# Two-layer network with gated recurrence, convolution, attention and squared-ReLU MLP blocks

A Trainium2 kernel in raw Bass, and a series of changes to it. Each change is traced through the code, then its result is given.

Each engine has its own instruction list and one semaphore that counts those of its instructions issued with `inc`; every such call returns a token, and later calls name the tokens they must wait for. Most weights stream by DMA through five `RAW` buffers. Most of them are split by ScalarE and VectorE into a high and a low `F32R` part in six `WH`/`WL` pairs, while the products in `XR_WHOLE` read `RAW` directly. The first block multiplies the scaled input `XG` by the `xr` weights, applies a four-tap convolution in `xr_evac` and `taps`, forms gates with small matmuls, and runs a linear recurrence with `tensor_tensor_scan`. `Ring` and `Buf` hand out PSUM banks and scratch tiles, and `done` records the tokens that the next user of a buffer waits for.

## The inputs

The reference program's inputs, by name, type and shape:

~~~text
x: float32 [1, 256, 1024]
norm_mix_g: float32 [2, 1024]
norm_mlp_g: float32 [2, 1024]
final_norm_g: float32 [1024]
rec_w_in: float32 [1, 1024, 2048]
rec_conv_w: float32 [1, 4, 1024]
rec_conv_b: float32 [1, 1024]
rec_w_a: float32 [1, 4, 256, 256]
rec_b_a: float32 [1, 1024]
rec_w_x: float32 [1, 4, 256, 256]
rec_b_x: float32 [1, 1024]
rec_lambda: float32 [1, 1024]
rec_w_out: float32 [1, 1024, 1024]
att_w_in: float32 [1, 1024, 1736]
att_kv_norm_g: float32 [1, 128]
att_w_uk: float32 [1, 16, 64, 128]
att_w_uv: float32 [1, 16, 128, 64]
att_w_o: float32 [1, 1024, 1024]
rel_bias: float32 [32, 16]
mlp_w_up: float32 [2, 1024, 4096]
mlp_w_down: float32 [2, 4096, 1024]
c_2: float32 [1, 1024]
ctx_2: float32 [1, 256, 1024]
c_ctx_2: float32 [1024]
norm_g_2: float32 [1, 1024]
w_ada_2: float32 [1, 1024, 3072]
b_ada_2: float32 [1, 3072]
w_in_2: float32 [1, 1024, 8704]
q_norm_g_2: float32 [1, 64]
k_norm_g_2: float32 [1, 64]
rpb_2: float32 [1, 8, 15, 31]
conv_short_w_2: float32 [1, 3, 512]
conv_conf_w_2: float32 [1, 31, 512]
conv_conf_b_2: float32 [1, 512]
ln_conf_g_2: float32 [1, 512]
ln_conf_b_2: float32 [1, 512]
w_out_a_2: float32 [1, 512, 1024]
w_out_b_2: float32 [1, 512, 1024]
w_out_c_2: float32 [1, 512, 1024]
w_o_2: float32 [1, 1024, 1024]
~~~

## The kernel

This version passes the check below. Parts that the changes do not touch are left out, as marked.

~~~python
import math
import numpy as np
import concourse.bass as bass
from concourse import mybir
ACT = mybir.ActivationFunctionType
ALU = mybir.AluOpType
AX = mybir.AxisListType
F32 = mybir.dt.float32
F32R = mybir.dt.float32r
D = 1024
T = 256
EPS = 1e-6
FF = 4096
NEG = -1e30
NRAW = 5
NW = 6
AHEAD_H = 5
AHEAD_L = 4
XR_WHOLE = (0, 1, 4, 5, 6, 7)
VEC_COLS = (
    ("mix0", 8), ("mlp0", 8), ("mix1", 8), ("mlp1", 8), ("fin", 8),
    ("conv_w", 32), ("conv_b", 8), ("b_a", 8), ("b_x", 8), ("lam", 8),
    ("kvg", 1), ("g2", 8), ("b_ada", 24), ("qg", 1), ("kg", 1),
    ("short_w", 12), ("conf_w", 124), ("conf_b", 4), ("ln_g", 4), ("ln_b", 4),
)
CON_COLS = (("ident", 128), ("causal", 384), ("window", 64), ("sel", 2),
            ("i1024", 2), ("i128", 2), ("i512", 2), ("bucket", 384))
KEPT = 584
def columns(cols):
    at, n = {}, 0
    for name, c in cols:
        at[name] = (n, n + c)
        n += c
    return at, n
class Engine:
    def __init__(self, sem):
        self.sem, self.n, self.ops, self.known = sem, 0, [], {}
    def __call__(self, fn, *after, inc=True):
        waits = wanted(after, self.known)
        for sem, value, seen in waits:
            for s, v in seen.items():
                if self.known.get(s, 0) < v:
                    self.known[s] = v
        self.ops.append(([(s, v) for s, v, _ in waits], fn, inc))
        if not inc:
            return None
# ... lines 47 to 50 left out
    def play(self, engine):
        for waits, fn, inc in self.ops:
            for sem, value in waits:
                engine.wait_ge(sem, value)
            ins = fn(engine)
            if inc:
                ins.then_inc(self.sem, 1)
def wanted(after, known):
    best = {}
    todo = list(after)
    while todo:
        tok = todo.pop()
        if tok is None:
            continue
# ... lines 65 to 75 left out
class Ring:
    def __init__(self, items):
        self.items, self.i = [x if isinstance(x, Buf) else Buf(x) for x in items], -1
    def next(self):
        for _ in self.items:
            self.i = (self.i + 1) % len(self.items)
            b = self.items[self.i]
            if not b.busy:
                b.busy = True
                return b
        raise AssertionError("every buffer is in use")
    def held(self):
        return all(b.busy for b in self.items)
class Buf:
    def __init__(self, t):
        self.t, self.free, self.busy = t, (), False
    def done(self, *toks):
        self.free, self.busy = toks, False
# ... lines 94 to 96 left out
):
    semaphores = []
    def sem(name):
        semaphores.append(nc.alloc_semaphore(name))
        return semaphores[-1]
    PE, A, V, G = (Engine(sem(n)) for n in ("s_pe", "s_act", "s_dve", "s_pool"))
    SP = Engine(sem("s_sp"))
    VC, NVEC = columns(VEC_COLS)
    CC, NCON = columns(CON_COLS)
    top = [16512]
    END = 229344
    def place(name, shape, dt=F32, at=None):
        size = 4
        for s in shape[1:]:
            size *= s
        size = (size + 31) // 32 * 32
        if at is None:
            off = top[0]
            top[0] += size
        else:
            off = at[0]
            at[0] += size
        assert off + size <= END, (name, off + size - END)
        return nc.alloc_sbuf_tensor_at(name, list(shape), dt, offset=off)
    CON = place("sb_con", [128, KEPT])
    assert CC["bucket"][0] == KEPT
    VEC = place("sb_vec", [128, NVEC])
    RAW = [place(f"raw{i}", [128, 2048]) for i in range(NRAW)]
    WH = [place(f"wh{i}", [128, 1024], F32R) for i in range(NW)]
    WL = [place(f"wl{i}", [128, 1024], F32R) for i in range(NW)]
    X = place("x", [128, 8, 256])
    XH = place("xh", [128, 8, 256], F32R)
    XL = place("xl", [128, 8, 256], F32R)
    RS = place("rs", [128, 256])
    SQA = place("sqa", [128, 256])
    SQB = [place(f"sqb{i}", [128, 256]) for i in range(2)]
    SQX = place("sqx", [128, 256])
    TMP = Ring([place(f"tmp{i}", [128, 256]) for i in range(4)])
    NEGH = place("negh", [128, 32])
    TINY = place("tiny", [128, 64])
    ADA = place("ada", [128, 24])
    ADC = place("adc", [128, 16])
    SMALL = place("small", [128, 128])
    GX, GC, G0, LNH = (place(n, [128, 8]) for n in ("gx", "gc", "g0", "lnh"))
    HALF = top[0]
    top[0] += 16384
    ARENA = top[0]
    def vc(name, i=0, n=1):
        lo = VC[name][0] + i
        return VEC[:, lo:lo + n]
    def cc(name):
        return CON[:, CC[name][0]:CC[name][1]]
    ident = cc("ident")
    PSUM = [nc.alloc_psum_tensor(f"ps{i}", [128, 512], F32) for i in range(6)]
    PAIR = nc.alloc_psum_tensor("ps67", [128, 1024], F32)
    MAIN = Ring(PSUM[0:4])
    AUX = [Buf(p) for p in PSUM[4:6] + [PAIR[:, 0:512], PAIR[:, 512:1024]]]
    def act(out, in_, func, *after, scale=1.0, bias=0.0, accum=None):
        return A(lambda e: e.activation(out, in_, func, bias=bias, scale=scale, accum_out=accum), *after)
    def copy(out, in_, *after, scale=1.0):
        return A(lambda e: e.activation(out, in_, ACT.Copy, scale=scale), *after)
    def tt(out, a, b, op, *after, eng=V):
        return eng(lambda e: e.tensor_tensor(out, a, b, op=op), *after)
    def ts(out, a, s1, op0, *after, s2=None, op1=None, eng=V):
        if op1 is None:
            return eng(lambda e: e.tensor_scalar(out, a, s1, None, op0=op0), *after)
        return eng(lambda e: e.tensor_scalar(out, a, s1, s2, op0=op0, op1=op1), *after)
    def stt(out, a, s, b, op0, op1, *after, accum=None):
        return V(lambda e: e.scalar_tensor_tensor(out, a, s, b, op0=op0, op1=op1, accum_out=accum), *after)
    def mm(out, lhsT, rhs, *after, start=True, stop=True, inc=None):
        return PE(lambda e: e.matmul(out, lhsT, rhs, start=start, stop=stop), *after,
                  inc=stop if inc is None else inc)
    def transpose(out, in_, *after, inc=True):
        return PE(lambda e: e.matmul(out, in_, ident, is_transpose=True), *after, inc=inc)
    def f32(ap):
        return ap.bitcast(F32)
    dma_n = {}
    def dma(out, in_, s, *after, eng=SP):
        eng(lambda e: e.dma_start(out, in_).then_inc(s, 16), *after, inc=False)
        dma_n[s] = dma_n.get(s, 0) + 16
        return (s, dma_n[s], {**eng.known, s: dma_n[s]})
# ... lines 178 to 180 left out
    def pair(names, w, k0, c0, cols=256, nk=8):
        src = w[k0:k0 + nk * 128, c0:c0 + cols].rearrange("(k p) c -> p k c", p=128)
        n = nk * cols
        ci = len(chunks)
        chunks.append(([(slice(0, n), nk, src)], len(names)))
        for j, name in enumerate(names):
            def view(raw, j=j):
                return raw[:, 0:n].rearrange("p (k c) -> p k c", k=nk)[:, :, j * 128:(j + 1) * 128]
            uses.append((name, ci, view))
    def plan():
        for j in range(2):
            pair([f"xr{j}"], rec_w_in, 0, 1024 + j * 128, cols=128)
        for j in (5, 6, 7):
            pair([f"xr{2 * j - 8}", f"xr{2 * j - 7}"], rec_w_in, 0, j * 256)
        for j in range(4):
            pair([f"gate{2 * j}", f"gate{2 * j + 1}"], rec_w_in, 0, j * 256)
# ... lines 197 to 203 left out
        for j in range(2):
            src = w_in2[:, 1024 + j * 256:1280 + j * 256].rearrange("(k p) c -> p k c", p=128)
            chunks.append(([(slice(0, 2048), 8, src)], 2))
            for u in range(2):
                uses.append((f"v2.{j}.{u}", len(chunks) - 1, lambda raw, u=u: raw[:, u * 1024:(u + 1) * 1024]
                             .rearrange("p (k c) -> p k c", k=4)))
        for j in range(2):
# ... lines 211 to 220 left out
        for i, w in ((1, w_out_b), (0, w_out_a), (2, w_out_c)):
            for j in range(4):
                pair([f"m{i}.{2 * j}", f"m{i}.{2 * j + 1}"], w_in2, 0, 5632 + i * 1024 + j * 256)
                src = w[:, j * 256:(j + 1) * 256].rearrange("(k p) c -> p k c", p=128)
                chunks.append(([(slice(0, 1024), 4, src)], 1))
                uses.append((f"out{i}.{j}", len(chunks) - 1,
                             lambda raw: raw[:, 0:1024].rearrange("p (k c) -> p k c", k=4)))
        for j in range(4):
            pair([f"fo{2 * j}", f"fo{2 * j + 1}"], w_o2, 0, j * 256)
    def plan_mlp(l):
        for j in range(16):
            pair([f"up{l}.{2 * j}", f"up{l}.{2 * j + 1}"], mlp_up[l], 0, j * 256)
        for j in range(4):
            for k in range(4):
                pair([f"dn{l}.{2 * j}.{k}", f"dn{l}.{2 * j + 1}.{k}"], mlp_down[l], k * 1024, j * 256)
    def plan_att():
        src = att_w_in[:, 1536:1736].rearrange("(k p) c -> p k c", p=128)
        ci = len(chunks)
        chunks.append(([(slice(0, 1600), 8, src)], 2))
        def view(raw, lo, hi):
            return raw[:, 0:1600].rearrange("p (k c) -> p k c", k=8)[:, :, lo:hi]
        uses.append(("qi3", ci, lambda raw: view(raw, 0, 128)))
        uses.append(("kw", ci, lambda raw: view(raw, 128, 200)))
        pair(["c", "qi0"], att_w_in, 0, 1024)
        pair(["qi1", "qi2"], att_w_in, 0, 1280)
        ci = len(chunks)
        chunks.append(([(slice(0, 2048), 2, att_kv.rearrange("p (c k) -> p c k", c=2))], 2))
        for j, name in enumerate(("uk", "uv")):
            uses.append((name, ci, lambda raw, j=j: raw[:, j * 1024:(j + 1) * 1024].rearrange(
                "p (k c) -> p k c", k=8)))
        for j in range(4):
# ... lines 252 to 255 left out
    WHOLE = {f"xr{f}" for f in XR_WHOLE}
    split = [u for u in uses if u[0] not in WHOLE]
    whole = [u for u in uses if u[0] in WHOLE]
    class Stream:
        def __init__(self):
            self.loaded, self.highs, self.lows, self.taken = 0, 0, 0, 0
            self.tok = [None] * len(chunks)
            self.left = [c[1] for c in chunks]
            self.readers = [[] for _ in chunks]
            self.w = Ring(list(zip(WH, WL)))
            self.tiles = {}
        def load(self, limit=None):
            while self.loaded < (len(chunks) if limit is None else limit):
                c = self.loaded
                prev = c - NRAW
                if prev >= 0 and self.left[prev]:
                    return
                after = self.readers[prev] if prev >= 0 else ()
                s = s_raw[c % NRAW]
                for sl, nk, src in chunks[c][0]:
                    dst = RAW[c % NRAW][:, sl].rearrange("p (k c) -> p k c", k=nk)
                    self.tok[c] = dma(dst, src, s, after)
                self.loaded += 1
        def used(self, c, *toks):
            self.readers[c].extend(toks)
            self.left[c] -= 1
            self.load()
        def high(self):
            name, c, view = split[self.highs]
            assert c < self.loaded
            b = self.w.next()
            b.raw = view(RAW[c % NRAW])
            nk, cols = b.raw.shape[1], b.raw.shape[2]
            b.H, b.L = (x[:, 0:nk * cols].rearrange("p (k c) -> p k c", k=nk) for x in b.t)
            b.th = copy(b.H, b.raw, self.tok[c], b.free)
            self.tiles[self.highs] = b
            self.highs += 1
        def low(self):
            b = self.tiles[self.lows]
            b.tl = tt(b.L, b.raw, f32(b.H), ALU.subtract, b.th, b.free)
            self.used(split[self.lows][1], b.th, b.tl)
            self.lows += 1
        def take(self, name):
            i = self.taken
            assert split[i][0] == name, (split[i][0], name)
            ahead_h = min(AHEAD_H, 1 + i // 2)
            ahead_l = min(AHEAD_L, ahead_h)
            while self.highs < min(i + ahead_h + 1, len(split)):
                if self.highs > i and self.w.held():
                    break
                self.high()
                if self.lows < min(i + ahead_l + 1, self.highs - 1):
                    self.low()
            while self.lows < min(i + ahead_l + 1, self.highs):
                self.low()
            self.taken += 1
            return self.tiles.pop(i)
        def take_whole(self, name):
            n, c, view = whole.pop(0)
            assert n == name, (n, name)
            return view(RAW[c % NRAW]), self.tok[c], c
    s_in = sem("s_in")
    s_con = sem("s_con")
    s_x = [sem(f"s_x{i}") for i in range(4)]
    xv = xT.rearrange("(t p) n -> p t n", p=128)
    ws = Stream()
    ws.load(1)
    t_in = dma(VEC[:], vec[:], s_in)
    t_x = [dma(X[:, 2 * i:2 * i + 2], xv[:, 2 * i:2 * i + 2], s_x[i]) for i in range(4)]
    ws.load(3)
    t_con = dma(CON[:], con[:, 0:KEPT], s_con)
    ws.load(4)
    RIW = place("riw", [128, 4, 2, 2, 256], at=[HALF])
    s_ri = [sem(f"s_ri{n}") for n in range(4)]
    t_ri = []
    for n in range(4):
        for m, w in enumerate((rec_w_a, rec_w_x)):
            t = dma(RIW[:, n, m], w[n].rearrange("(j p) i -> p j i", p=128), s_ri[n])
        t_ri.append(t)
        if n == 1:
            ws.load(5)
    ws.load()
    t_negh = G(lambda e: e.memset(NEGH[:], -0.5))
    def tile_mm(out, w, xh, xl, xth, xtl, order=range(8), free=(), start=True, stop=True, keep=False, first=0):
        n = len(order)
        tok = None
        for i, k in enumerate(order):
            wi = first + i
            mm(out, w.H[:, wi], xh[:, k], w.th, xth[k], free, start=start and i == 0, stop=False)
# ... lines 345 to 350 left out
    VAR, RST = TINY[:, 0:2], TINY[:, 2:4]
    class Rms:
        def __init__(self, squared=False, dst=None):
            self.t_acc, self.t_last, self.phase, self.squared, self.dst = None, None, 0, squared, dst
            self.tok = self.tok2 = None
        def add(self, t, src, tok):
            if t == 0:
                self.t_acc = act(SQA[:], src, ACT.Square, tok, state["sqa"])
                return
            b = SQB[t % 2]
            ts_ = act(b[:], src, ACT.Square, tok, state["sqb"][t % 2])
            if t < 7:
                self.t_acc = tt(SQA[:], SQA[:], b[:], ALU.add, ts_, self.t_acc)
                state["sqb"][t % 2] = self.t_acc
            else:
                self.t_last = ts_
        def step(self):
            self.phase += 1
            if self.phase == 1:
                p = AUX[0]
                inv = cc("i1024")
                for b in range(2):
                    o = p.t[:, 2 * b:2 * b + 2]
                    mm(o, SQA[:, b * 128:(b + 1) * 128], inv, self.t_acc, t_con, p.free, start=True, stop=False)
                    tok = mm(o, SQB[1][:, b * 128:(b + 1) * 128], inv, self.t_last, start=False, stop=True)
                state["sqa"] = tok
                state["sqb"][1] = tok
                tv = ts(VAR, p.t[:, 0:4:2], EPS, ALU.add, tok, state["tiny"])
                p.done(tv)
                self.t_rst = tt(RST, VAR, NEGH[:, 0:2], ALU.pow, tv, t_negh, state["rstok"], eng=G)
                state["tiny"] = self.t_rst
            elif self.phase == 2:
                p = AUX[1]
                for b in range(2):
                    tok = mm(p.t[:, b * 128:(b + 1) * 128], RST[:, b:b + 1].to_broadcast([128, 128]), ident,
                             self.t_rst, p.free, t_con)
                state["rstok"] = tok
                if self.squared:
                    self.tok2 = act(RS[:], p.t[:, 0:256], ACT.Square, tok, state["rs"])
                    p.done(self.tok2)
                elif self.dst is not None:
                    self.tok = copy(self.dst[:], p.t[:, 0:256], tok)
                    p.done(self.tok)
                else:
                    self.tok = copy(RS[:], p.t[:, 0:256], tok, state["rs"])
                    p.done(self.tok)
        @property
        def ready(self):
            return self.phase >= 2
# ... lines 400 to 402 left out
    def scale_split(t, gain):
        xth[t] = copy(XH[:, t], X[:, t], xt[t], x_free[0], t_in, scale=gain)
        xtl[t] = stt(XL[:, t], X[:, t], gain, f32(XH[:, t]), ALU.mult, ALU.subtract, xth[t], x_free[0])
    def add_to_x(t, src, tok, rms, gain):
        xt[t] = tt(X[:, t], X[:, t], src, ALU.add, tok, xt[t], xth[t], xtl[t])
        scale_split(t, gain)
        rms.add(t, X[:, t], xt[t])
        return xt[t]
    s_out = sem("s_out")
    ov = outT.rearrange("(t p) n -> p t n", p=128)
    def out_tile(t):
        dma(ov[:, t], X[:, t], s_out, xt[t])
    def run(n, mmf, evac, rms, need_rs=True):
        pend = []
        for i in range(n):
            pend.append((i, mmf(i)))
            if rms and not rms.ready:
                rms.step()
            if not need_rs or rms is None or rms.ready:
                for p in pend:
                    evac(*p)
                pend = []
        assert not pend
    at = [ARENA]
    XRP = place("xrp", [128, 8, 260], at=at)
    XC = place("xc", [128, 8, 256], at=at)
    YH = place("yh", [128, 8, 256], F32R, at=at)
    YL = place("yl", [128, 8, 256], F32R, at=at)
    GL = place("gl", [128, 8, 256], at=at)
    RR = place("rr", [128, 8, 256], at=at)
    II = place("ii", [128, 8, 256], at=at)
    XG = GL
    TH = XRP[:, :, 0:256]
    t_pad = G(lambda e: e.memset(XRP[:, :, 0:3], 0.0))
    rms = Rms()
    xgt = [None] * 8
    for t in range(8):
        xgt[t] = ts(XG[:, t], X[:, t], vc("mix0", t), ALU.mult, t_x[t // 2], t_in)
        rms.add(t, X[:, t], xt[t])
    for t in range(8):
        xth[t] = copy(XH[:, t], XG[:, t], xgt[t])
        xtl[t] = tt(XL[:, t], XG[:, t], f32(XH[:, t]), ALU.subtract, xth[t])
    S = [SMALL[:, 8 * i:8 * i + 8] for i in range(11)]
    lam = vc("lam", 0, 8)
    cneg, cpos, t_c = S[9], S[10], [None]
    rate = [
        lambda q: stt(S[0], lam, -1.0, lam, ALU.mult, ALU.max, t_in),
        lambda q: act(S[1], S[0], ACT.Exp, q, scale=-1.0),
        lambda q: ts(S[2], S[1], 2.0, ALU.add, q),
        lambda q: V(lambda e: e.reciprocal(S[3], S[2]), q),
        lambda q: tt(S[4], S[1], S[3], ALU.mult, q),
        lambda q: tt(S[5], S[4], S[4], ALU.mult, q),
        lambda q: ts(S[6], S[5], 1.0 / 13, ALU.mult, q),
    ] + [
        lambda q, n=n: stt(S[6], S[6], 1.0 / n, S[5], ALU.add, ALU.mult, q) for n in (11, 9, 7, 5, 3)
    ] + [
        lambda q: stt(S[6], S[6], 1.0, S[4], ALU.add, ALU.mult, q),
        lambda q: ts(S[7], lam, -1.0, ALU.mult, q, s2=0.0, op1=ALU.max),
        lambda q: stt(S[8], S[6], 2.0, S[7], ALU.mult, ALU.add, q),
        lambda q: ts(S[9], S[8], -8.0, ALU.mult, q),
        lambda q: ts(S[10], S[8], 8.0, ALU.mult, q),
    ]
    def decay_rate(n=1):
        for _ in range(min(n, len(rate))):
            t_c[0] = rate.pop(0)(t_c[0])
    ct = [None] * 8
    def xr_mm(f, between=None):
        b = MAIN.next()
        o = b.t[:, 0:256]
        if f in XR_WHOLE:
            w, tw, c = ws.take_whole(f"xr{f}")
            for k in range(8):
                if k == 4 and between:
                    between()
                tok = mm(o, w[:, k], XG[:, k], tw, xgt[k], b.free, start=k == 0, stop=k == 7)
            ws.used(c, tok)
            return b, tok
        w = ws.take(f"xr{f}")
        if between:
            tile_mm(o, w, XH, XL, xth, xtl, order=range(4), free=b.free, stop=False, keep=True)
            between()
            return b, tile_mm(o, w, XH, XL, xth, xtl, order=range(4, 8), start=False, first=4)
        return b, tile_mm(o, w, XH, XL, xth, xtl, free=b.free)
    t_xr = [None] * 8
    def xr_evac(f, bt):
        b, tok = bt
        q = tt(XRP[:, f, 3:259], b.t[:, 0:256], RS[:], ALU.mult, tok, rms.tok)
        b.done(q)
        state["rs"] = q
        t_xr[f] = q, act(XC[:, f], XRP[:, f, 0:256], ACT.Identity, q, t_pad, scale=vc("conv_w", f), bias=vc("conv_b", f))
    def taps(f):
        q = t_xr[f]
        for k in range(1, 4):
            q = stt(XC[:, f], XRP[:, f, k:k + 256], vc("conv_w", 8 * k + f), XC[:, f], ALU.mult, ALU.add, q)
            decay_rate(2)
        ct[f] = q
    gt = [None] * 8
    gate_bank = {}
    def gate_mm(f):
        w, b = ws.take(f"gate{f}"), MAIN.next()
        tok = tile_mm(b.t[:, 0:256], w, XH, XL, xth, xtl, free=b.free)
        if f == 7:
            x_free[0] = tok
        gate_bank[f] = b, tok
    def gate_evac(f):
        b, tok = gate_bank.pop(f)
        q = tt(GL[:, f], b.t[:, 0:256], RS[:], ALU.mult, tok)
        b.done(q)
        state["rs"] = q
        gt[f] = q
    it, rt, thk, xct = [None] * 8, [None] * 8, [None] * 8, [None] * 8
    ri_banks = Ring([AUX[2], AUX[3], AUX[0], AUX[1]])
    def block_gates(n):
        for t in (2 * n, 2 * n + 1):
            for m in range(2):
                b = ri_banks.next()
                for j in range(2):
                    k = 2 * n + j
                    tok = mm(b.t[:, 0:256], RIW[:, n, m, j, 128 * (t % 2):128 * (t % 2) + 128], XC[:, k], t_ri[n],
                             ct[k], b.free, start=j == 0, stop=j == 1)
                dst, bias = (RR, "b_a") if m == 0 else (II, "b_x")
                q = act(dst[:, t], b.t[:, 0:256], ACT.Sigmoid, tok, bias=vc(bias, t))
                b.done(q)
                if m == 0:
                    rt[t] = q
                else:
                    it[t] = q
        xct[2 * n] = xct[2 * n + 1] = tok
        for t in (2 * n, 2 * n + 1):
            thk[t] = act(TH[:, t], RR[:, t], ACT.Tanh, rt[t], t_c[0], ct[t], scale=cpos[:, t:t + 1])
    def input_gate(n):
        for t in (2 * n, 2 * n + 1):
            it[t] = tt(II[:, t], II[:, t], XC[:, t], ALU.mult, it[t], ct[t])
    q_a, q_v, q_s = {}, {}, {}
    yth, ytl = [None] * 8, [None] * 8
    def decay(tiles):
        def squared(t):
            b = TMP.next()
            q = act(b.t[:], RR[:, t], ACT.Square, q_a[t], b.free)
            q_v[t] = stt(TH[:, t], b.t[:], 1.0, TH[:, t], ALU.add, ALU.mult, q, thk[t])
            b.done(q_v[t])
        for n, t in enumerate(tiles):
            q_a[t] = act(RR[:, t], RR[:, t], ACT.Exp, thk[t], scale=cneg[:, t:t + 1])
            if n:
                squared(tiles[n - 1])
        squared(tiles[-1])
    def scan(tiles):
        def run_(t):
            q_s[t] = V(lambda e: e.tensor_tensor_scan(XC[:, t], RR[:, t], II[:, t], 0.0, op0=ALU.mult, op1=ALU.add),
                       q_u[t], q_a[t], it[t], xct[t])
        for n, t in enumerate(tiles):
            q = act(TH[:, t], TH[:, t], ACT.Sqrt, q_v[t])
            q_u[t] = tt(II[:, t], II[:, t], TH[:, t], ALU.mult, q, it[t])
            if n:
                run_(tiles[n - 1])
        run_(tiles[-1])
    def gelu(t):
        q_g[t] = act(GL[:, t], GL[:, t], ACT.Gelu_apprx_tanh, gt[t])
    def gated(tiles):
        def low_part(t):
            ytl[t] = tt(YL[:, t], GL[:, t], f32(YH[:, t]), ALU.subtract, yth[t])
        for n, t in enumerate(tiles):
            q = tt(GL[:, t], XC[:, t], GL[:, t], ALU.mult, q_s[t], q_g[t])
            yth[t] = copy(YH[:, t], GL[:, t], q)
            if n:
                low_part(tiles[n - 1])
        low_part(tiles[-1])
    q_u, q_g = {}, {}
    xr = [xr_mm(0), xr_mm(1)]
    rms.step()
    xr.append(xr_mm(2, rms.step))
    xr_evac(0, xr[0])
    xr.append(xr_mm(3))
    for f in range(8):
        if f < 7:
            xr_evac(f + 1, xr[f + 1])
        taps(f)
        if f < 4:
            xr.append(xr_mm(f + 4))
        if f in (2, 4, 6, 7):
            block_gates(max(f - 2, 0) // 2 if f < 7 else 3)
        if f in (4, 6):
            input_gate(f // 2 - 2)
        if f == 5:
            gate_mm(0)
    gate_evac(0)
    input_gate(2)
    gate_mm(1)
    input_gate(3)
    decay(range(8))
    gate_mm(2)
    gate_evac(1)
    gate_mm(3)
    scan(range(8))
    gate_evac(2)
    gate_mm(4)
    gate_evac(3)
    for t in range(4):
        gelu(t)
    gate_mm(5)
    gate_evac(4)
    gated((0, 1, 2, 3))
    gate_mm(6)
    gate_evac(5)
    gelu(4)
    gelu(5)
    gate_mm(7)
    gated((4, 5))
    gate_evac(6)
    gate_evac(7)
    gelu(6)
    gelu(7)
    gated((6, 7))
    at = [HALF]
    CB = place("cb", [128, 2, 1024], at=at)
    at_a = at[0]
    EB = place("eb", [16, 384], at=at)
    RB = place("rb", [32, 16], at=at)
    BUCKET = place("bucket", [32, 384], at=at)
    e_dram = nc.dram_tensor("e_scratch", (16, 128, 256), F32, kind="Internal").ap()
    s_e, s_cb = sem("s_e"), sem("s_cb")
    dma(RB[:], rel_bias[:], s_in, xct)
    t_rb = dma(BUCKET[:], con[0:32, KEPT:NCON], s_in, xct)
    t_cb = dma(CB[:].rearrange("p a b -> p (a b)"), bass.AP(cond.tensor, 0, [[0, 128], [1, 2048]]), s_cb, xct)
    rms = Rms(squared=True)
    def ro_mm(f):
        w, b = ws.take(f"ro{f}"), MAIN.next()
        n = 0
        for k in range(8):
# ... lines 632 to 637 left out
    def ro_evac(f, bt):
        b, tok = bt
        b.done(add_to_x(f, b.t[:, 0:256], tok, rms, vc("mlp0", f)))
    run(8, ro_mm, ro_evac, None)
    q = mm(AUX[2].t[0:16, 0:384], RB[:], BUCKET[:], t_rb, AUX[2].free)
# ... lines 643 to 646 left out
    def mlp(l, rms, finish):
        at = [ARENA]
        HH = place(f"hh{l}", [128, 32, 256], F32R, at=at)
        HL = place(f"hl{l}", [128, 32, 256], F32R, at=at)
        hth, htl = [None] * 32, [None] * 32
        last = [None]
        def up_mm(f):
            w, b = ws.take(f"up{l}.{f}"), MAIN.next()
            last[0] = tile_mm(b.t[:, 0:256], w, XH, XL, xth, xtl, free=b.free)
            return b, last[0]
        def up_evac(f, bt):
            b, tok = bt
            r, s = TMP.next(), TMP.next()
            q = act(r.t[:], b.t[:, 0:256], ACT.Relu, tok, r.free)
            b.done(q)
            hth[f] = act(HH[:, f], r.t[:], ACT.Square, q)
            sq = act(s.t[:], r.t[:], ACT.Square, q, s.free)
            r.done(hth[f], sq)
            htl[f] = tt(HL[:, f], s.t[:], f32(HH[:, f]), ALU.subtract, sq, hth[f])
# ... lines 666 to 668 left out
            if l == 1:
                context(f)
        run(32, up_mm, up_evac, rms, need_rs=False)
        x_free[0] = last[0]
        for j in range(4):
            bs = [MAIN.next(), MAIN.next()]
            for k in range(4):
                for i in range(2):
                    w = ws.take(f"dn{l}.{2 * j + i}.{k}")
                    b = bs[i]
                    tok = tile_mm(b.t[:, 0:256], w, HH, HL, hth, htl, order=range(8 * k, 8 * k + 8),
                                  free=b.free, start=k == 0, stop=k == 3)
                    if k == 3:
                        m = TMP.next()
                        q = tt(m.t[:], b.t[:, 0:256], RS[:], ALU.mult, tok, rms.tok2, m.free)
                        b.done(q)
                        state["rs"] = q
# ... lines 686 to 688 left out
    def attention(rms, rms_next):
        at = [ARENA]
        QI = place("qi", [128, 4, 256], at=at)
        KI = place("ki", [128, 256], at=at)
        WT = place("wt", [128, 256], at=at)
        s_ki = sem("s_ki")
        RT = Ring([place(f"rt{i}", [128, 384], at=at) for i in range(2)])
        at2 = [ARENA]
        SX = Ring([place(f"sx{i}", [128, 384], at=at2) for i in range(3)])
        PT = Ring([place(f"pt{i}", [128, 384], at=at2) for i in range(2)])
        at = [max(at[0], at2[0])]
        SC = place("score", [128, 384], at=at)
        MK = place("mask", [128, 384], at=at)
        C = place("c", [128, 256], at=at)
        CSQ = place("csq", [128, 256], at=at)
        CH = place("ch", [128, 256], F32R, at=at)
        CL = place("cl", [128, 256], F32R, at=at)
        KK = place("kk", [128, 8, 256], at=at)
        VV = place("vv", [128, 2, 1024], at=at)
        at_q = at[0]
        Q = place("q", [128, 8, 256], at=at)
        BM = Ring([place(f"bm{i}", [128, 384], at=at) for i in range(2)])
        OS = Ring([place(f"os{i}", [128, 2, 128], at=at) for i in range(2)])
        OH = place("oh", [128, 8, 256], F32R, at=[at_q])
        OL = place("ol", [128, 8, 256], F32R, at=at)
        BT = place("bt", [128, 16, 256], at=[HALF])
        RQ, CVAR, CRS = TINY[:, 4:6], TINY[:, 6:8], TINY[:, 8:10]
        WI = SMALL[:, 0:16]
        M8 = [SMALL[:, 16 + 8 * i:24 + 8 * i] for i in range(2)]
        MN, SM, RC = (SMALL[:, 32 + 32 * i:64 + 32 * i] for i in range(3))
# ... lines 719 to 723 left out
        def product(name):
            w, b = ws.take(name), MAIN.next()
            tok = tile_mm(b.t[:, 0:256], w, XH, XL, xth, xtl, free=b.free)
            return b, tok
        def qi_evac(j, bt):
            b, tok = bt
            qit[j] = copy(QI[:, j], b.t[:, 0:256], tok)
            b.done(qit[j])
        def kw_mm():
            w, b = ws.take("kw"), MAIN.next()
            return b, tile_mm(b.t[0:72, 0:256], w, XH, XL, xth, xtl, free=b.free)
        def kw_evac(bt):
            b, tok = bt
            q = tt(KI[0:64, :], b.t[0:64, 0:256], RS[0:64, :], ALU.mult, tok, rms.tok)
            kit[0] = (q, dma(KI[64:128, :], KI[0:64, :], s_ki, q, eng=A))
            q = copy(WT[64:72, :], b.t[64:72, 0:256], tok)
            b.done(kit[0][0], q)
            return q
        def wi_flip(tok):
            p = AUX[2]
            for blk in range(2):
                wit[0] = PE(lambda e, blk=blk: e.matmul(
                    p.t[:, 8 * blk:8 * blk + 8], WT[64:72, blk * 128:blk * 128 + 128], ident[64:72, 64:72],
                    is_transpose=True), tok, p.free)
            q = stt(RQ, RST, 8 ** -0.5 * 64 ** -0.5, RST, ALU.mult, ALU.mult, rms.t_rst)
            state["rstok"] = (state["rstok"], q)
            for blk in range(2):
# ... lines 751 to 754 left out
        def c_evac(bt):
            b, tok = bt
            q = tt(C[:], b.t[:, 0:256], RS[:], ALU.mult, tok)
            b.done(q)
            return act(CSQ[:], C[:], ACT.Square, q)
        def c_norm1(tok):
            p = AUX[0]
            for blk in range(2):
                q = mm(p.t[:, 2 * blk:2 * blk + 2], CSQ[:, blk * 128:blk * 128 + 128], cc("i128"), tok, p.free)
            q = ts(CVAR, p.t[:, 0:4:2], EPS, ALU.add, q)
            p.done(q)
            return tt(CRS, CVAR, NEGH[:, 0:2], ALU.pow, q, eng=G)
# ... lines 767 to 851 left out
        def q_tile(m):
            b, tok = product(f"q{m}")
            qt[m] = tt(Q[:, m], b.t[:, 0:256], RS[:], ALU.mult, tok)
            b.done(qt[m])
            state["rs"] = qt[m]
            if m == 7:
                x_free[0] = tok
        LB = Ring(AUX[0:2])
        TB, OB = AUX[2], AUX[3]
# ... lines 861 to 884 left out
        def flip(h):
            u = unit[h]
            for i in range(3):
                tok = transpose(TB.t[:, i * 128:(i + 1) * 128], u["s"].t[:, i * 128:(i + 1) * 128], u["exp"], TB.free)
            u["s"].done(tok)
            u["p"] = PT.next()
            u["pt"] = copy(u["p"].t[:], TB.t[:, 0:384], tok, u["p"].free)
            TB.done(u["pt"])
# ... lines 893 to 908 left out
        def outputs(m):
# ... lines 910 to 915 left out
            TB.done(otl[m])
        def step(k):
            if k < 16:
                logits(k)
            if 0 <= k - 1 < 16:
                flip(k - 1)
            if 0 <= k - 2 < 16:
                values(k - 2)
            if k >= 4 and k % 2 == 0:
                outputs((k - 4) // 2)
# ... lines 926 to 938 left out
    HCH = place("hch", [128, 8, 256], F32R, at=[HALF])
    HCL = place("hcl", [128, 8, 256], F32R, at=[HALF + 8192])
    CTX = place("ctx", [128, 8, 256], at=[HALF + 8192])
# ... lines 942 to 961 left out
    class Final:
        def __init__(self):
            self.acc, self.last, self.phase = [None, None], [None, None], 0
        def finish(self, t, src, tok):
# ... lines 966 to 977 left out
            return xt[t]
        def step(self):
            self.phase += 1
            if self.phase == 1:
                p = AUX[0]
                for i, acc in enumerate((SQA, SQX)):
                    for b in range(2):
                        o = p.t[:, 4 * i + 2 * b:4 * i + 2 * b + 2]
                        sl = slice(b * 128, b * 128 + 128)
                        mm(o, acc[:, sl], cc("i1024"), self.acc[i], p.free, start=True, stop=False)
                        tok = mm(o, self.last[i][0].t[:, sl], cc("i1024"), self.last[i][1], start=False)
                for b, _ in self.last:
                    b.done(tok)
                q = ts(TINY[:, 16:18], p.t[:, 0:4:2], EPS, ALU.add, tok)
                q = stt(TINY[:, 18:20], TINY[:, 16:18], EPS, p.t[:, 4:8:2], ALU.mult, ALU.add, q)
                p.done(q)
                self.t_pow = tt(TINY[:, 20:24], TINY[:, 16:20], NEGH[:, 0:4], ALU.pow, q, eng=G)
            elif self.phase == 2:
                p = AUX[1]
                for b in range(4):
                    tok = mm(p.t[:, b * 128:(b + 1) * 128], TINY[:, 20 + b:21 + b].to_broadcast([128, 128]), ident,
                             self.t_pow, p.free)
                self.tok = copy(SQX[:], p.t[:, 256:512], tok)
                self.tok1 = copy(RS[:], p.t[:, 0:256], tok, state["rs"])
                p.done(self.tok1)
    def block2(final, context):
        at = [HALF]
        SA = place("sa", [128, 4, 256], at=at)
        SCZ = place("scz", [128, 4, 256], at=at)
        YBL = place("ybl", [128, 4, 256], F32R, at=at)
        at_m = at[0]
        CGT = place("cgt", [128, 2, 256], at=at)
        BY = place("by", [128, 2, 256], at=at)
        at[0] = max(at[0], HALF + 16384)
        CV = place("cv", [128, 4, 258], at=at)
        MACC = place("macc", [128, 8, 256], at=[at_m])
        at_kv = at[0]
        K, KC = (place(n, [128, 4, 256], at=at) for n in ("k2", "kc2"))
        VL, VX = (place(n, [128, 2, 512], at=at) for n in ("v2", "vc2"))
        at2 = [at_kv]
        MH, ML = (place(n, [128, 8, 256], F32R, at=at2) for n in ("mh", "ml"))
        at_q = at[0]
        Q = place("q2", [128, 4, 256], at=at)
        YAH = place("yah", [128, 4, 256], F32R, at=[at_q])
        YAL = place("yal", [128, 4, 256], F32R, at=at)
        YBH = place("ybh", [128, 4, 256], F32R, at=at)
        at_u = at[0]
        UP = place("up2", [128, 4, 286], at=at)
        YCH = place("ych", [128, 4, 256], F32R, at=[at_u])
        at_c = at[0]
        CA = place("ca", [128, 4, 256], at=at)
        YCL = place("ycl", [128, 4, 256], F32R, at=[at_c])
        NB = place("nb", [128, 8 * 384 + 256], at=at)
        at_s = at[0]
        S = Ring([place(f"s2{i}", [128, 512], at=at) for i in range(2)])
        PT = Ring([place(f"pt2{i}", [128, 512], at=at) for i in range(2)])
        RE = place("re", [128, 16, 64], at=[at_s])
        OS = Ring([place(f"os2{i}", [128, 2, 128], at=at) for i in range(2)])
        RSL = SQB[0]
        T2 = Ring(TMP.items + [Buf(place("t2", [128, 256], at=at)), Buf(SQB[1])])
        T2.items[5].free = state["sqb"]
        HV, HR = SMALL[:, 0:16], SMALL[:, 16:32]
        QG = SMALL[:, 32:33]
        MN, SM, RC = (SMALL[:, 40 + 16 * i:56 + 16 * i] for i in range(3))
        LV, LR = TINY[:, 24:26], TINY[:, 26:28]
        class HeadNorm:
            def __init__(self, dst, gain, p, free=()):
                self.dst, self.gain, self.p, self.free = dst, gain, p, free
                self.sq, self.raw, self.tok = [None] * 4, [None] * 4, [None] * 4
            def add(self, f, b, tok):
                o = b.t[:, 0:256]
                self.raw[f] = copy(self.dst[:, f], o, tok, self.free)
                s = T2.next()
                q = act(s.t[:], o, ACT.Square, tok, s.free)
                b.done(q)
                self.sq[f] = (s, q)
            def sums(self, f):
                s, q = self.sq[f]
                for b in range(2):
                    self.t_sum = mm(self.p.t[:, 4 * f + 2 * b:4 * f + 2 * b + 2], s.t[:, b * 128:b * 128 + 128],
                                    cc("sel"), q, self.p.free)
                s.done(self.t_sum)
            def scale(self):
                q = ts(HV, self.p.t[:, 0:16], EPS, ALU.add, self.t_sum, hn["v"])
                self.p.done(q)
                hn["v"] = q = tt(HR, HV, NEGH[:, 0:16], ALU.pow, q, hn["r"], eng=G)
                hn["r"] = self.t_re = V(lambda e: e.tensor_copy(
                    RE[:], HR.unsqueeze(2).to_broadcast([128, 16, 64])), q, hn["re"])
# ... lines 1066 to 1080 left out
        def product(name, xh=XH, xl=XL, th=xth, tl=xtl, w=None, keep=False):
            w = w or ws.take(name)
            b = MAIN.next()
            return b, tile_mm(b.t[:, 0:256], w, xh, xl, th, tl, free=b.free, keep=keep)
# ... lines 1085 to 1149 left out
        def window_bias(h):
            nb = NB[:, h * 384:(h + 1) * 384].rearrange("p (u c) -> p u c", u=6)
            nbt[h] = stt(nb, nb, -1.0, cc("window").unsqueeze(1).to_broadcast([128, 6, 64]), ALU.mult, ALU.add, t_nb, t_con)
        LB = Ring(AUX[0:2])
        TB, OB = AUX[2], AUX[3]
# ... lines 1155 to 1157 left out
        def prenorm(n):
            xt[n] = stt(X[:, n], X[:, n], vc("fin", n), RS[:], ALU.mult, ALU.mult, final.tok1, xt[n], xth[n], xtl[n])
# ... lines 1160 to 1226 left out
        CONV = (3, 0, 3, 3, 4)
        taps = [(t, j) for pr in (0, 2) for j in range(31) for t in (pr, pr + 1)]
        def convolve(n):
            for _ in range(min(n, len(taps))):
# ... lines 1231 to 1237 left out
                else:
                    cat[t] = stt(CA[:, t], UP[:, t, j:j + 256], w, CA[:, t], ALU.mult, ALU.add, cat[t])
        def twice_sigmoid_times(dst, zb, ztok, other, *after):
            t = T2.next()
            q = act(t.t[:], zb.t[:, 0:256], ACT.Tanh, ztok, t.free, scale=0.5)
            q = stt(dst, t.t[:], 1.0, other, ALU.add, ALU.mult, q, *after)
            t.done(q)
            return q
# ... lines 1246 to 1417 left out
    w_dram = nc.dram_tensor("w_scratch", (120, 64, 64), F32, kind="Internal").ap()
# ... lines 1419 to 1422 left out
    AW = Ring([place(f"aw{i}", [128, 1024], at=at) for i in range(2)])
    s_aw = [sem(f"s_aw{i}") for i in range(2)]
    ada_bufs, ada_toks = [], {"junk": AUX[2].free, "next": 0}
    def ada_load():
        n = ada_toks["next"]
        ada_toks["next"] += 1
        b = AW.next()
        b.load = dma(b.t[:], w_adaT[n * 128:(n + 1) * 128, :], s_aw[n % 2], b.free, t_e)
        ada_bufs.append(b)
# ... lines 1432 to 1478 left out
        def _(e):
            SP.play(e)
            e.wait_ge(s_out, dma_n[s_out])
        @block.tensor
        def _(e):
            PE.play(e)
        @block.scalar
        def _(e):
            A.play(e)
        @block.vector
        def _(e):
            V.play(e)
        @block.gpsimd
        def _(e):
            G.play(e)
def t5_bucket(dist):
    n = np.maximum(dist, 0)
    nf = np.maximum(n, 1).astype(np.float32)
    large = 16 + (np.log(nf / np.float32(16)) / np.float32(math.log(8.0)) * np.float32(16)).astype(np.int32)
    return np.where(n < 16, n, np.minimum(large, 31))
# ... lines 1499 to 1501 left out
    def put(name, a):
        con[:a.shape[0], CC[name][0]:CC[name][1]] = a
# ... lines 1504 to 1519 left out
    def cols(a):
        return a.reshape(-1, 128).T
    def twice(a):
        return np.concatenate([a, a]).reshape(128, 1)
    def taps(a):
        return np.concatenate([cols(r) for r in a], 1)
# ... lines 1526 to 1546 left out
def kernel(**inputs):
# ... lines 1548 to 1551 left out
    for name, a in layout(inputs).items():
        a = np.ascontiguousarray(a)
        arrays[f"in_{name}_dram"] = a
        args.append(nc.dram_tensor(f"in_{name}_dram", a.shape, mybir.dt.from_np(a.dtype), kind="ExternalInput").ap())
    args.append(nc.dram_tensor("out_0_dram", (1024, 256), F32, kind="ExternalOutput").ap())
# ... lines 1557 to 1560 left out
~~~

## The check

Each version is built for the chip and then run in the instruction-level simulator with its race detector on. The run must end, and the outputs must be finite and agree with the reference within bounds. A version can fail by a data race (a PSUM bank conflict among them), a semaphore race, a deadlock, NaN or inf, wrong values, a read of memory that it has not written, or a refusal by the build. The simulator fills memory that was never written with NaN and refuses most reads of bytes that still belong to an earlier tile.

## Change 1, to the kernel above

~~~diff
--- before.py
+++ after.py
@@ -16,7 +16,7 @@
 NW = 6
 AHEAD_H = 5
 AHEAD_L = 4
-XR_WHOLE = (0, 1, 4, 5, 6, 7)
+XR_WHOLE = range(8)
 VEC_COLS = (
     ("mix0", 8), ("mlp0", 8), ("mix1", 8), ("mlp1", 8), ("fin", 8),
     ("conv_w", 32), ("conv_b", 8), ("b_a", 8), ("b_x", 8), ("lam", 8),
@@ -322,7 +322,7 @@
     ws.load(1)
     t_in = dma(VEC[:], vec[:], s_in)
     t_x = [dma(X[:, 2 * i:2 * i + 2], xv[:, 2 * i:2 * i + 2], s_x[i]) for i in range(4)]
-    ws.load(3)
+    ws.load(2)
     t_con = dma(CON[:], con[:, 0:KEPT], s_con)
     ws.load(4)
     RIW = place("riw", [128, 4, 2, 2, 256], at=[HALF])
@@ -438,8 +438,9 @@
     xgt = [None] * 8
     for t in range(8):
         xgt[t] = ts(XG[:, t], X[:, t], vc("mix0", t), ALU.mult, t_x[t // 2], t_in)
+    for t in range(8):
         rms.add(t, X[:, t], xt[t])
-    for t in range(8):
+    def xg_split(t):
         xth[t] = copy(XH[:, t], XG[:, t], xgt[t])
         xtl[t] = tt(XL[:, t], XG[:, t], f32(XH[:, t]), ALU.subtract, xth[t])
     S = [SMALL[:, 8 * i:8 * i + 8] for i in range(11)]
@@ -462,9 +463,8 @@
         lambda q: ts(S[9], S[8], -8.0, ALU.mult, q),
         lambda q: ts(S[10], S[8], 8.0, ALU.mult, q),
     ]
-    def decay_rate(n=1):
-        for _ in range(min(n, len(rate))):
-            t_c[0] = rate.pop(0)(t_c[0])
+    for part in rate:
+        t_c = part(t_c)
     ct = [None] * 8
     def xr_mm(f, between=None):
         b = MAIN.next()
@@ -494,7 +494,6 @@
         q = t_xr[f]
         for k in range(1, 4):
             q = stt(XC[:, f], XRP[:, f, k:k + 256], vc("conv_w", 8 * k + f), XC[:, f], ALU.mult, ALU.add, q)
-            decay_rate(2)
         ct[f] = q
     gt = [None] * 8
     gate_bank = {}
@@ -512,7 +511,8 @@
         gt[f] = q
     it, rt, thk, xct = [None] * 8, [None] * 8, [None] * 8, [None] * 8
     ri_banks = Ring([AUX[2], AUX[3], AUX[0], AUX[1]])
-    def block_gates(n):
+    ri_bank = {}
+    def block_mm(n):
         for t in (2 * n, 2 * n + 1):
             for m in range(2):
                 b = ri_banks.next()
@@ -520,16 +520,17 @@
                     k = 2 * n + j
                     tok = mm(b.t[:, 0:256], RIW[:, n, m, j, 128 * (t % 2):128 * (t % 2) + 128], XC[:, k], t_ri[n],
                              ct[k], b.free, start=j == 0, stop=j == 1)
-                dst, bias = (RR, "b_a") if m == 0 else (II, "b_x")
+                ri_bank[t, m] = b, tok
+        xct[2 * n] = xct[2 * n + 1] = tok
+    def block_gates(n):
+        for t in (2 * n, 2 * n + 1):
+            for m, (dst, bias) in enumerate(((RR, "b_a"), (II, "b_x"))):
+                b, tok = ri_bank.pop((t, m))
                 q = act(dst[:, t], b.t[:, 0:256], ACT.Sigmoid, tok, bias=vc(bias, t))
                 b.done(q)
-                if m == 0:
-                    rt[t] = q
-                else:
-                    it[t] = q
-        xct[2 * n] = xct[2 * n + 1] = tok
+                (rt, it)[m][t] = q
         for t in (2 * n, 2 * n + 1):
-            thk[t] = act(TH[:, t], RR[:, t], ACT.Tanh, rt[t], t_c[0], ct[t], scale=cpos[:, t:t + 1])
+            thk[t] = act(TH[:, t], RR[:, t], ACT.Tanh, rt[t], t_c, ct[t], scale=cpos[:, t:t + 1])
     def input_gate(n):
         for t in (2 * n, 2 * n + 1):
             it[t] = tt(II[:, t], II[:, t], XC[:, t], ALU.mult, it[t], ct[t])
@@ -568,9 +569,10 @@
                 low_part(tiles[n - 1])
         low_part(tiles[-1])
     q_u, q_g = {}, {}
-    xr = [xr_mm(0), xr_mm(1)]
+    xr = [xr_mm(0)]
     rms.step()
-    xr.append(xr_mm(2, rms.step))
+    xr.append(xr_mm(1, rms.step))
+    xr.append(xr_mm(2))
     xr_evac(0, xr[0])
     xr.append(xr_mm(3))
     for f in range(8):
@@ -578,16 +580,24 @@
             xr_evac(f + 1, xr[f + 1])
         taps(f)
         if f < 4:
+            xg_split(2 * f)
+            xg_split(2 * f + 1)
+        if f % 2:
+            block_mm(f // 2)
+        if f in (2, 4, 6):
+            block_gates(f // 2 - 1)
+        if f in (3, 5, 7):
+            input_gate(f // 2 - 1)
+        if f < 4:
             xr.append(xr_mm(f + 4))
-        if f in (2, 4, 6, 7):
-            block_gates(max(f - 2, 0) // 2 if f < 7 else 3)
-        if f in (4, 6):
-            input_gate(f // 2 - 2)
         if f == 5:
             gate_mm(0)
+        if f in (2, 3, 4):
+            ws.high()
+            ws.low()
+    gate_mm(1)
     gate_evac(0)
-    input_gate(2)
-    gate_mm(1)
+    block_gates(3)
     input_gate(3)
     decay(range(8))
     gate_mm(2)
~~~

The change computes the decay rate up front, divides `block_gates` into `block_mm` and `block_gates`, spreads the `XH`/`XL` split over the loop and prepares gate weights early. Two things are to be checked: whether `block_gates` releases all four `ri_banks` before each next `block_mm`, and whether the direct `ws.high()` and `ws.low()` calls find their chunks loaded and leave counters that `take` accepts.

`ri_banks` has four entries, and `block_mm(n)` takes four: two tiles times two gates. `block_gates(n)` pops the same four from `ri_bank` and calls `b.done(q)` on each with its Sigmoid token. `block_mm` runs at `f` = 1, 3, 5, 7 and `block_gates` at 2, 4, 6 and after the loop, so every set is released one turn before the next is taken. The next matmul on a bank waits for that Sigmoid through `b.free`.

With all `xr` names whole, `split` starts `gate0`, `gate1`, `gate2`, in chunks 5, 5 and 6 behind the five `xr` chunks. Finishing `xr0` and `xr1` empties chunks 0 and 1, so `used` has loaded chunks 5 and 6 before `f == 2`. The three `high` calls take three of six unused `WH`/`WL` pairs, and each `low` follows its `high`.

`highs` and `lows` both stand at 3 when `gate_mm(0)` takes index 0. There `ahead_h` is 1, both `while` conditions ask for less than 2, and `tiles.pop(0)` returns a tile with `th` and `tl` set.

Verdict: it passes the check.

Result: the version passed the check.

## Change 2, to the kernel above

~~~diff
--- before.py
+++ after.py
@@ -16,7 +16,7 @@
 NW = 6
 AHEAD_H = 5
 AHEAD_L = 4
-XR_WHOLE = (0, 1, 4, 5, 6, 7)
+XR_WHOLE = range(8)
 VEC_COLS = (
     ("mix0", 8), ("mlp0", 8), ("mix1", 8), ("mlp1", 8), ("fin", 8),
     ("conv_w", 32), ("conv_b", 8), ("b_a", 8), ("b_x", 8), ("lam", 8),
@@ -439,12 +439,12 @@
     for t in range(8):
         xgt[t] = ts(XG[:, t], X[:, t], vc("mix0", t), ALU.mult, t_x[t // 2], t_in)
         rms.add(t, X[:, t], xt[t])
-    for t in range(8):
+    def xg_split(t):
         xth[t] = copy(XH[:, t], XG[:, t], xgt[t])
         xtl[t] = tt(XL[:, t], XG[:, t], f32(XH[:, t]), ALU.subtract, xth[t])
     S = [SMALL[:, 8 * i:8 * i + 8] for i in range(11)]
     lam = vc("lam", 0, 8)
-    cneg, cpos, t_c = S[9], S[10], [None]
+    cneg, cpos, t_c = S[9], S[10], None
     rate = [
         lambda q: stt(S[0], lam, -1.0, lam, ALU.mult, ALU.max, t_in),
         lambda q: act(S[1], S[0], ACT.Exp, q, scale=-1.0),
@@ -462,9 +462,8 @@
         lambda q: ts(S[9], S[8], -8.0, ALU.mult, q),
         lambda q: ts(S[10], S[8], 8.0, ALU.mult, q),
     ]
-    def decay_rate(n=1):
-        for _ in range(min(n, len(rate))):
-            t_c[0] = rate.pop(0)(t_c[0])
+    for part in rate:
+        t_c = part(t_c)
     ct = [None] * 8
     def xr_mm(f, between=None):
         b = MAIN.next()
@@ -494,7 +493,6 @@
         q = t_xr[f]
         for k in range(1, 4):
             q = stt(XC[:, f], XRP[:, f, k:k + 256], vc("conv_w", 8 * k + f), XC[:, f], ALU.mult, ALU.add, q)
-            decay_rate(2)
         ct[f] = q
     gt = [None] * 8
     gate_bank = {}
@@ -529,7 +527,7 @@
                     it[t] = q
         xct[2 * n] = xct[2 * n + 1] = tok
         for t in (2 * n, 2 * n + 1):
-            thk[t] = act(TH[:, t], RR[:, t], ACT.Tanh, rt[t], t_c[0], ct[t], scale=cpos[:, t:t + 1])
+            thk[t] = act(TH[:, t], RR[:, t], ACT.Tanh, rt[t], t_c, ct[t], scale=cpos[:, t:t + 1])
     def input_gate(n):
         for t in (2 * n, 2 * n + 1):
             it[t] = tt(II[:, t], II[:, t], XC[:, t], ALU.mult, it[t], ct[t])
@@ -577,23 +575,29 @@
         if f < 7:
             xr_evac(f + 1, xr[f + 1])
         taps(f)
+        xg_split(f)
+        if f in (1, 3):
+            block_gates(f // 2)
         if f < 4:
             xr.append(xr_mm(f + 4))
-        if f in (2, 4, 6, 7):
-            block_gates(max(f - 2, 0) // 2 if f < 7 else 3)
-        if f in (4, 6):
-            input_gate(f // 2 - 2)
+        if f in (2, 4):
+            input_gate(f // 2 - 1)
         if f == 5:
-            gate_mm(0)
+            decay(range(4))
+        if f == 7:
+            scan(range(4))
+    gate_mm(0)
+    block_gates(2)
     gate_evac(0)
     input_gate(2)
+    block_gates(3)
     gate_mm(1)
     input_gate(3)
-    decay(range(8))
+    decay(range(4, 8))
     gate_mm(2)
     gate_evac(1)
     gate_mm(3)
-    scan(range(8))
+    scan(range(4, 8))
     gate_evac(2)
     gate_mm(4)
     gate_evac(3)
~~~

The change takes all `xr` weights whole, computes the decay rate up front, moves the `XH`/`XL` split and the first four tiles' decay and scan into the tap loop, and issues those tiles' gates earlier in it. Two things are to be checked: whether `scan(range(4))` overwrites `XC` only after its `block_gates` and `input_gate` readers finish, and whether every `XG` reader finishes before `gate_evac` writes the aliased `GL`.

`run_` overwrites `XC[:, t]` after waiting for `q_u[t], q_a[t], it[t], xct[t]`. For tiles 0 to 3 the matmul readers belong to `block_gates(0)` at `f == 1` and `block_gates(1)` at `f == 3`, each reading only its own pair `k = 2 * n + j`. `xct` holds the token of the last of the eight matmuls, and the Trainium skill's TensorE page states that matmuls complete in program order. `input_gate(0)` at `f == 2` and `input_gate(1)` at `f == 4` leave in `it[t]` the token of the product that read `XC[:, t]`. `scan(range(4))` comes at `f == 7`, behind all of them.

`XG = GL` is read by the `xr` matmuls, the `XH` copies and the `XL` subtractions. `xr_mm(7)` is issued at `f == 3`, before `gate_mm(0)` on the same engine, and `gate_evac(0)` waits for `gate_mm(0)`. That product waits for `xth[k]` over `range(8)`, so the copies are done. The eight subtractions precede `scan(range(4))`, whose `run_` makes VectorE wait for later counts of its own semaphore, `q_u[t]`, before `gate_evac(0)` is reached.

Verdict: it passes the check.

Result: the version passed the check.

## Change 3, to the kernel above

~~~diff
--- before.py
+++ after.py
@@ -16,7 +16,7 @@
 NW = 6
 AHEAD_H = 5
 AHEAD_L = 4
-XR_WHOLE = (0, 1, 4, 5, 6, 7)
+XR_WHOLE = range(8)
 VEC_COLS = (
     ("mix0", 8), ("mlp0", 8), ("mix1", 8), ("mlp1", 8), ("fin", 8),
     ("conv_w", 32), ("conv_b", 8), ("b_a", 8), ("b_x", 8), ("lam", 8),
~~~

The change adds `xr2` and `xr3` to the products that multiply unsplit weights from `RAW` with `XG`. Two things are to be checked: whether the sum of `xr_mm(2)` survives the `rms.step` matmuls issued between its fourth and fifth steps, and whether the `split` list, now starting at `gate0`, matches the order of the `take` calls with each chunk loaded by then.

`xr_mm(2, rms.step)` now takes the whole path, where `between()` runs at `k == 4`. `MAIN` hands it `PSUM[2]`, after `PSUM[0]` and `PSUM[1]`. The step called there is phase 2, whose matmuls write `AUX[1]`, that is `PSUM[5]`. Each tensor is `[128, 512]` F32, 2048 bytes per partition, one bank. The PSUM page of the Trainium skill says that a starting matmul clears the written bits of the bank containing its output and of no other. The bits of `PSUM[2]` stay set, and the steps with `k` from 4 to 7, where `start` is false, add to the partial sum.

The kernel's takes begin `xr2`, `xr3`, `gate0`, each checked by the name assert in `take`. Moving the first two names to `whole` leaves `gate0` at index 0 and the rest in order. `gate_mm(0)` is issued at `f == 5`, after `xr_mm(7)`; by then all five `xr` chunks have `left` 0 and chunks 5 to 9 are loaded. `gate0` to `gate7` lie in chunks 5 to 8. Every later name has an index two lower, so `min(AHEAD_H, 1 + i // 2)` reaches no further ahead. Whenever `take` calls `high`, `lows` is at most one behind `highs`, so the tiles of the chunk five earlier are already split and its buffer has been reloaded.

Verdict: it passes the check.

Result: the version passed the check.

## Change 4, on top of change 3

~~~diff
--- before.py
+++ after.py
@@ -494,7 +494,6 @@
         q = t_xr[f]
         for k in range(1, 4):
             q = stt(XC[:, f], XRP[:, f, k:k + 256], vc("conv_w", 8 * k + f), XC[:, f], ALU.mult, ALU.add, q)
-            decay_rate(2)
         ct[f] = q
     gt = [None] * 8
     gate_bank = {}
~~~

The change removes the `decay_rate(2)` call from the loop in `taps`. Two things are to be checked: whether the three successive updates of `XC[:, f]` in `taps` remain ordered by their tokens when nothing is issued between them, and whether `cpos` and `cneg` are written, with `t_c[0]` covering those writes, before `block_gates` and `decay` read them as scales.

In `taps`, `q` starts as `t_xr[f]`, the pair of tokens for the `XRP` row and for the Identity that first fills `XC[:, f]`. Each of the three `stt` calls for `k` = 1, 2, 3 waits for `q` and replaces it with its own token, and `ct[f]` keeps the third. The Trainium skill's VectorE page says that one Vector instruction does not make its result safe for the next without a semaphore; these tokens are that wait, so the updates stay ordered.

`cneg` is `S[9]` and `cpos` is `S[10]`, both slices of `SMALL`. Their writers are the last two of the 17 lambdas in `rate`, and a lambda is issued only by `rate.pop(0)` inside `decay_rate`. The removed line was its only call before the gates, so none of the 17 is issued and `t_c[0]` stays None, which `wanted` skips.

`block_gates(0)` at `f == 2` then issues the Tanh with `scale=cpos[:, t:t + 1]`, and ScalarE reads a part of `SMALL` that nothing has written. `decay` would read `cneg` the same way, but it waits for `thk[t]` and comes later.

Verdict: it reads memory that it has not written, or goes out of bounds.

Result: the version read memory that it had not written, or went out of bounds.

~~~text
RuntimeError: Attempt to read data for sbuf tensor small_84 (id: 41) accessed memory that's uninitialized
~~~
